# A change to a kernel

A Trainium2 kernel in raw Bass. Each change is traced through the code before it is run; then its result is given, and at the end why.

## The inputs

From the reference program:

~~~python
D_MODEL = 1024
BATCH = 1
SEQ = 256
DEPTH = 2
N_MIXERS = 2
PLE_DIM = 256
FFN_HIDDEN = ((8 * D_MODEL // 3 + 255) // 256) * 256
DA_HEADS = 8
DA_HEAD_DIM = D_MODEL // (2 * DA_HEADS)
Q_BLOCK = 128
NA_HEADS = 16
NA_HEAD_DIM = D_MODEL // NA_HEADS
GRID_W = 64
NA_KR = 8
NA_KC = 16
NORM_EPS = 1e-6
SUBLN_EPS = 1e-5
DEPTH_2 = 1
N_META = 16
D_MIX = D_MODEL
HEAD_DIM = 64
D_ATTN = D_MIX // 2
N_ATTN_HEADS = D_ATTN // HEAD_DIM
D_CONV = D_MIX - D_ATTN
N_CONV_GROUPS = D_CONV // HEAD_DIM
CONV_WIDTH = 3
D_FF = 4 * D_MODEL
EPS = 1e-5
NEG_INF = -1e30
D_IN_PROJ = 3 * D_ATTN + N_ATTN_HEADS + 3 * D_CONV
_drawn_inputs = setup_inputs
def setup_inputs(seed=0):
    out = dict(first_inputs(seed))
    for name, value in second_inputs(seed + 1).items():
        if name != "x":
            out[name + "_2"] = value
    return out
def setup_inputs(seed=0):
    import zlib
    import numpy as np
    out = dict(_drawn_inputs(seed))
    spreads = {}
    factors = {'norm_ple': 4.416,
     'da_lambda_k1': 8.0,
     'da_lambda_q2': 8.0,
     'out_norm_g_2': 3.834,
     'norm_mlp_g_2': 3.586,
     'final_norm_g_2': 2.697}
    for name, (base, spread) in spreads.items():
        noise = np.random.default_rng([zlib.crc32(name.encode()), seed]).standard_normal(out[name].shape)
        drawn = base * np.exp(spread * noise) if base else spread * noise
        out[name] = __import__('jax').numpy.asarray(drawn.astype(out[name].dtype))
    for name, factor in factors.items():
        out[name] = (out[name] * factor).astype(out[name].dtype)
    return out
~~~

## The kernel

This version passes the check below. Parts that the changes do not touch are left out, as marked.

~~~python
import math
from contextlib import ExitStack
import concourse.bass as bass
from concourse import mybir
ALU = mybir.AluOpType
ACT = mybir.ActivationFunctionType
F32 = mybir.dt.float32
F32R = mybir.dt.float32r
I32 = mybir.dt.int32
AX_X = mybir.AxisListType.X
P = 128
D = 1024
S = 256
TB = S // P
META = 16
T = META + S
KD = D // P
X0 = 64
XP = X0 + S
# ... lines 20 to 31 left out
GRID = 64
# ... lines 33 to 37 left out
        self.sem = sem
# ... lines 39 to 42 left out
def two_blocks_kernel(nc, t, out):
    ctx = ExitStack()
    with ctx:
        def sb(name, shape, dt=F32):
            return ctx.enter_context(nc.sbuf_tensor(name, shape, dt))
# ... lines 48 to 63 left out
        PARTS = [("q", 0), ("k", 0), ("v", 0), ("k", 1), ("v", 1), ("q", 2), ("k", 2), ("v", 2), ("q", 3), ("k", 3), ("v", 3)]
        first = {}
        ffn_shape = {}
        for l in range(LAYERS):
# ... lines 68 to 81 left out
            for j in range(n_it + 1):
                if j < n_it:
                    first["up", l, j] = len(units)
# ... lines 85 to 99 left out
        for kh in range(2):
# ... lines 101 to 104 left out
        for j in range(n_it + 1):
            if j < n_it:
                first["up", 2, j] = len(units)
                add_cols(t["w_ff1_2"][0], j * 512)
            if j >= 1:
                first["down", 2, j - 1] = len(units)
                add_rows(t["w_ff2_2"][0], 4 * (j - 1))
                add_rows(t["w_ff2_2"][0], 4 * (j - 1) + 2)
        NU = len(units)
        raw = sb("raw", [P, RAW, UNIT])
        wh = sb("wh", [P, RING, UNIT], F32R)
# ... lines 116 to 123 stand in the diff
        k_reg = kb_reg[:, 0:2176]
        b_reg = kb_reg[:, 2176:2176 + 16 * NEAR]
        v_reg = sb("v_reg", [P, 2048])
        ah = sb("ah", [P, 1024], F32R)
        al = sb("al", [P, 1024], F32R)
        p_in = sb("p_in", [P, 512])
        prob = sb("prob", [P, 3, 512])
        pt = sb("pt", [P, 2, 512])
        ident = sb("ident", [P, P])
# ... lines 133 to 143 left out
        x_last = sb("x_last", [P, KD, 2 * META], F32R)
# ... lines 145 to 151 left out
        gain_rows = sb("gain_rows", [KD, P])
        gain_cols = sb("gain_cols", [P, KD])
        bias_q = sb("bias_q", [P, 16])
        bias_q8 = sb("bias_q8", [P, 8])
        wf_raw = sb("wf_raw", [P, KD, 8])
# ... lines 157 to 162 left out
        bank = [ctx.enter_context(nc.psum_tensor(f"bank{i}", [P, 512], F32)) for i in range(8)]
# ... lines 164 to 169 left out
        e_s = q_reg[:, 0:1024].rearrange("p (b n) -> p b n", b=TB)
        a_s = v_reg[:, 0:1024].rearrange("p (b n) -> p b n", b=TB)
# ... lines 172 to 199 left out
        diag = pt[:, 1, 0:S]
        head_g = p_in[:, :]
        wf_h = ah[:, :].rearrange("p (k m) -> p k m", k=KD)
        wf_l = al[:, :].rearrange("p (k m) -> p k m", k=KD)
# ... lines 204 to 209 left out
        def tok(b):
            return slice(X0 + b * P, X0 + (b + 1) * P)
        NORMS = ["mix0", "ffn0", "ple0", "mix1", "ffn1", "ple1", "fin1", "mix2", "ffn2", "fin2"]
# ... lines 213 to 222 left out
        for n in NORMS:
# ... lines 224 to 226 left out
            elif n != "mix2":
# ... lines 228 to 233 left out
        ITS = [(l, j, b) for l in range(3) for j in range(ffn_shape[l][0]) for b in range(2)]
# ... lines 235 to 237 left out
        s_used = sem("unit_used")
# ... lines 239 to 291 left out
        act_e = Order(sem("act_e"), ITS)
        act_a = Order(sem("act_a"), ITS)
        a_turned = Order(sem("a_turned"), [k for k in ITS if k[0] < 2])
        a_hi = Order(sem("a_hi"), ITS)
        a_lo = Order(sem("a_lo"), ITS)
        s_up2 = sem("up_blocks_done")
# ... lines 298 to 303 left out
        s_piece = [[sem(f"unit{u}_piece{k}_landed") for k in range(4)] for u in range(PIECED)]
# ... lines 305 to 350 left out
        def used(eng, u):
            eng.wait_ge(s_used, u + 1)
        def wait(eng, order, *key):
            eng.wait_ge(order.sem, order.nth(*key))
        def split_count(u):
            return 4 * (u + 1) if u < PIECED else u + 1 + 3 * PIECED
        def first_bank(c, k):
            return bank[((6, 7, 2, 3), (4, 5, 6, 7))[c][k]][:, 0:S]
        def turn_bank(name, b, c):
            if name == "att0" and c == 0:
                return bank[2 * b]
# ... lines 362 to 367 stand in the diff
        STEPS = [[]] + [[s] for s in range(8)] + [[], [8], [9], [10], [11], [], [], [12], [13]]
        TAIL = 14
        FILLS = ({14: 1, 15: 3, 16: 1, 17: 1}, {14: 2, 15: 3, 16: 3, 17: 3})
        KEPT = (3, 4)
        def part_of_slot(slot):
            return PARTS[2 + slot // 2]
        def split_end(l, slot):
            part, c = part_of_slot(slot)
            return first[part, l, c] + (LEAD[slot] if l == 0 and slot < len(LEAD) else 4)
# ... lines 377 to 389 left out
        def head_rows(half):
            return slice(64 * half, 64 * half + 64)
# ... lines 392 to 395 left out
        def _(sp):
            def load_x(c):
                cols = slice(256 * c, 256 * c + 256)
                sp.dma_start(h[:, :, cols], t["x"][0].rearrange("(b p) n -> p b n", p=P)[:, :, cols]).then_inc(s_x[c], 16)
            load_x(0)
            for i in range(NU):
# ... lines 402 to 405 left out
                if i < PIECED:
# ... lines 407 to 411 left out
                    continue
                for c0, c1, src in units[i]:
                    sp.dma_start(dst[:, :, c0:c1], src).then_inc(s_raw[i % RAW], 16)
            rows = out[0].rearrange("(b p) n -> p b n", p=P)
            sp.wait_ge(s_final[0], 2)
            sp.dma_start(rows[:, 0, :], hn[:, 0, :]).then_inc(s_store, 16)
            sp.wait_ge(s_final[1], 1)
            sp.dma_start(rows[:, 1, 0:512], hn[:, 1, 0:512]).then_inc(s_store, 16)
# ... lines 420 to 426 left out
        def _(pool):
            own = [0]
            def link(ins):
                own[0] += 1
                ins.then_inc(s_pool, 1)
                pool.wait_ge(s_pool, own[0])
# ... lines 433 to 450 left out
            for r in range(2):
                half = grid_mask[GRID * r:GRID * r + GRID, :]
                low, high = half[:, 0:GRID - KC], half[:, KC:GRID]
# ... lines 454 to 465 left out
            with nc.allow_non_contiguous_dma("biases and convolution weights, a few KB"):
# ... lines 467 to 472 left out
                for at in (0, 64):
                    pool.dma_start(bf[at:at + 8, :], t["b_f_2"].rearrange("a h -> h a")).then_inc(s_small, 16)
# ... lines 475 to 489 left out
            for n, hd in enumerate([*range(8, 16), *range(8)]):
# ... lines 491 to 494 left out
                nc.gpsimd.tensor_tensor(near[:, hd, :].rearrange("p (j c) -> p j c", c=GRID), windows,
                                        grid_mask[:, :].unsqueeze(1).to_broadcast([P, 6, GRID]),
                                        ALU.add).then_inc(s_near, 1)
# ... lines 498 to 504 left out
            wait(pool, act_a, 1, ffn_shape[1][0] - 1, 1)
# ... lines 506 to 528 left out
            for half in range(2):
                rows = head_rows(half)
                pool.wait_ge(s_qcopied, half + 1)
# ... lines 532 to 534 left out
                wait(pool, q_scaled, 2, half)
            for half in range(2):
                rows = head_rows(half)
                pool.wait_ge(s_kcopied, half + 1)
# ... lines 539 to 541 left out
                wait(pool, k_ready, 2, half)
        @block.scalar
        def _(act):
            own = [0]
            split = [0]
            def link(ins):
                own[0] += 1
                ins.then_inc(s_act, 1)
                act.wait_ge(s_act, own[0])
            def split_to(n):
                while split[0] < min(n, NU):
# ... lines 553 to 556 left out
                    nc.scalar.activation(wh[:, i % RING, :], raw[:, i % RAW, :], ACT.Copy).then_inc(s_hi, 1)
# ... lines 558 to 568 left out
            def turn_hi(name, b, c):
# ... lines 570 to 572 left out
                nc.scalar.activation(xh[:, 4 * c:4 * c + 4, tok(b)],
                                     turn_bank(name, b, c)[:, :].rearrange("p (k s) -> p k s", k=4),
                                     ACT.Copy, scale=sub_col[:, 0:1] if name == "att0" else 1.0).then_inc(turned_hi.sem, 1)
# ... lines 576 to 582 left out
            def split_block(u, k):
                act.wait_ge(s_piece[u][k], 16)
                nc.scalar.activation(wh[:, u, 512 * k:512 * k + 512], raw[:, u, 512 * k:512 * k + 512],
                                     ACT.Copy).then_inc(s_hi, 1)
            act.dma_start(gain_rows[:, :], t["norm_mix"][0].rearrange("(k p) -> k p", p=P)).then_inc(s_gain_first, 16)
            act.wait_ge(s_gturned, 1)
            nc.scalar.activation(gain_cols[:, :], bank[5][:, 0:KD], ACT.Copy).then_inc(s_gcols, 1)
# ... lines 590 to 611 left out
            def spread_root(name, src):
# ... lines 613 to 615 left out
                nc.scalar.activation(r_cols[:, META:T], src[:, 0:S], ACT.Copy).then_inc(r_ready.sem, 1)
            spread_root("mix0", bank[4])
            def exponentials(l, s):
# ... lines 619 to 628 left out
                else:
# ... lines 630 to 632 left out
                    if b == 1:
                        link(ins)
                        flat = prob_2(s, 384)
                        ins = nc.scalar.activation(flat[:, T:T + META], flat[:, S:T], ACT.Copy)
                    ins.then_inc(exped.sem, 1)
            def copy_turned(l, i):
# ... lines 639 to 644 left out
                nc.scalar.activation(pt[:, i % 2, 0:n], bank[6][:, 0:n], ACT.Copy).then_inc(p_copied.sem, 1)
# ... lines 646 to 658 left out
            def hold_values(n):
                wait(act, valued, 1, 4 * n + 3)
                nc.scalar.activation(o_hold[:, n, :], bank[7][:, :], ACT.Copy).then_inc(o_held.sem, 1)
            def heads_hi(n):
# ... lines 663 to 668 left out
                nc.scalar.activation(xh[:, 2 * n:2 * n + 2, X0:XP], src.rearrange("p (g s) -> p g s", g=2),
                                     ACT.Copy).then_inc(turned_hi.sem, 1)
            def values_out(g):
                wait(act, valued, 0, 4 * g + 3)
                nc.scalar.activation(hn[:, :, 256 * g:256 * g + 256],
                                     bank[7][:, :].rearrange("p (b n) -> p b n", b=TB), ACT.Copy).then_inc(o_out0.sem, 1)
            def value_squares(g, blocks=(0, 1)):
# ... lines 676 to 681 left out
                for b in blocks:
                    for m in range(2):
                        at, col = P * (2 * b + m), 4 * b + 2 * (g % 2) + m
                        ins = nc.scalar.activation(head_junk[:, at:at + P], hn[:, b, P * (2 * g + m):P * (2 * g + m + 1)],
# ... lines 686 to 688 left out
            def last_values(b):
                wait(act, valued, 0, 14 + b)
                nc.scalar.activation(hn[:, b, 768:1024], bank[7 - 3 * b][:, 256 * b:256 * b + 256],
                                     ACT.Copy).then_inc(o_out0.sem, 1)
# ... lines 693 to 719 left out
            def feed_forward(l):
                n_it, kt, dn = ffn_shape[l]
                name = f"ffn{l}"
                for j in range(n_it):
                    u = first["up", l, j]
                    if j == 0:
                        squares_and_turns(f"wo{l}", name, 0)
                        squares_and_turns(f"wo{l}", name, 1)
                    split_to(u + 2 + 3)
                    if l == 2:
                        for i in range(2):
                            if i == 0:
                                act.wait_ge(s_up2, 3 * j + 2)
                            else:
# ... lines 734 to 741 stand in the diff
                            if j >= 1:
                                used(act, first["down", 2, j - 1] + i)
                            nc.scalar.activation(ah[:, 512 * i:512 * i + 512], a_s[:, i, :],
                                                 ACT.Copy).then_inc(a_hi.sem, 1)
                        continue
                    for b in range(TB):
                        if j == 0:
                            wait(act, rooted, name)
                        if b == 0:
# ... lines 751 to 753 left out
                        ins = nc.scalar.activation(e_s[:, b, 0:256], up_bank(j, b)[:, 0:256], ACT.Tanh,
                                                   scale=r_half[:, LATER.index(name), b:b + 1])
                        ins.then_inc(act_e.sem, 1)
                    split_to(u + 2 + (dn if j else 0) + 3)
                    for b in range(TB):
                        wait(act, a_turned, l, j, b)
                        nc.scalar.activation(ah[:, 0:256 * kt].rearrange("p (k s) -> p k s", s=S)[:, :, b * P:(b + 1) * P],
                                             bank[6 + b][:, 0:kt * P].rearrange("p (k s) -> p k s", s=P),
                                             ACT.Copy).then_inc(a_hi.sem, 1)
                split_to(first["down", l, n_it - 1] + dn + 3)
            for l in range(LAYERS):
# ... lines 765 to 772 left out
                def head_norms(c, b):
                    wait(act, head_root, c)
                    for m in range(4):
                        dst = hn[:, b, 512 * c + P * m:512 * c + P * (m + 1)]
                        at = 8 * c + 4 * b + m
                        ins = nc.scalar.activation(dst, dst, ACT.Copy, scale=hst[:, at:at + 1])
                    ins.then_inc(heads0.sem, 1)
                def v_copy(c):
                    used(act, first["v", 0, c])
                    cols = slice(256 * c, 256 * c + 256)
                    for b in range(TB):
                        ins = nc.scalar.activation(v_s[:, b, cols], part_bank("v", c)[:, S * b:S * b + S], ACT.Copy,
# ... lines 785 to 791 left out
                def emb_to_hi():
                    wait(act, emb_turned, l)
                    nc.scalar.activation(ah[:, 512:1024], bank[6][:, :], ACT.Copy).then_inc(emb_hi.sem, 1)
# ... lines 795 to 797 left out
                for slot, steps in enumerate(STEPS):
# ... lines 799 to 810 left out
                    if l == 0 and slot == META_SLOT:
                        wait(act, turned, "meta", 0, 0)
                        nc.scalar.activation(xh[:, :, X0 - META:X0], bank[6][:, 0:P].rearrange("p (k s) -> p k s", k=KD),
                                             ACT.Copy).then_inc(turned_hi.sem, 1)
# ... lines 815 to 834 left out
                def pp_out(b):
# ... lines 836 to 841 left out
                    for n in range(2):
                        ins = nc.scalar.activation(pp[:, b, 512 * n:512 * n + 512], pp_bank(b, n)[:, :], ACT.Copy, scale=0.5)
# ... lines 844 to 850 left out
                for n in range(2):
# ... lines 852 to 875 left out
                    if l == 1:
                        for b in range(TB):
                            wait(act, normed, "fin1", b, n)
                            at = 2 * T + 512 * (2 * n + b)
# ... lines 880 to 888 left out
            nc.scalar.activation(x_last[:, :, 0:META], xh[:, :, XP - META:XP].bitcast(F32), ACT.Copy).then_inc(s_last, 1)
# ... lines 890 to 892 left out
            for half in range(2):
                rows = head_rows(half)
# ... lines 895 to 901 left out
            for half in range(2):
                rows = head_rows(half)
# ... lines 904 to 912 left out
            nc.scalar.activation(kx[64:72, 0:8:2, :], f_c[64:72, :].unsqueeze(1).to_broadcast([8, 4, T]),
                                 ACT.Copy).then_inc(s_kcum, 1)
# ... lines 915 to 929 left out
            for i in range(2):
                act.wait_ge(s_ynormed, i + 1)
                nc.scalar.activation(xh[:, 4 + 2 * i:6 + 2 * i, X0:XP], y_s[:, 2 * i:2 * i + 2, :],
                                     ACT.Copy).then_inc(turned_hi.sem, 1)
# ... lines 934 to 946 left out
        def _(pe):
            def unit(u):
                pe.wait_ge(s_lo, split_count(u))
                return wh[:, u % RING, :], wl[:, u % RING, :]
# ... lines 951 to 973 left out
            def tokens_unit(u, kh, banks, name, first_kh, last_kh, cols=(tok(0), tok(1)), signal=None, fine=False):
                w_hi, w_lo = (w.rearrange("p (k n) -> p k n", k=4) for w in unit(u))
                for b, c in enumerate(cols):
# ... lines 977 to 993 left out
                    if b == len(cols) - 1:
                        ins.then_inc(s_used, 1)
# ... lines 996 to 998 left out
            def features_unit(u, kh, dst, shared, cols, name, fine=False, free=None, signal=None):
                w_hi, w_lo = (w.rearrange("p (k n) -> p k n", k=4) for w in unit(u))
                for b in range(TB):
                    need(name, b, kh)
                for m in range(4):
                    if free and kh == 0:
                        free(m)
                    cleared = shared and m % 2 == 1
                    for k in range(4):
                        ins = three(dst(m), (w_hi[:, k, m * P:(m + 1) * P], w_lo[:, k, m * P:(m + 1) * P]),
                                    x_of(4 * kh + k, cols), kh == 0 and k == 0 and not cleared,
                                    kh == 1 and k == 3)
                    if m == 3:
                        ins.then_inc(s_used, 1)
                    elif signal and kh == 1:
                        ins.then_inc(signal, 1)
                    if fine or m % 2 == 1:
                        yield
# ... lines 1017 to 1028 left out
            def first_pair(cols):
                for kh in range(2):
                    w_hi, w_lo = (w[:, kh, :].rearrange("p (k n) -> p k n", k=4) for w in (wh, wl))
                    for k in range(4):
                        wait(pe, first_lo, kh, k)
                        pe.wait_ge(s_lo, 4 * kh + k + 1)
                        for m in range(4):
                            ins = three(pair(0)(m), (w_hi[:, k, m * P:(m + 1) * P], w_lo[:, k, m * P:(m + 1) * P]),
# ... lines 1037 to 1039 left out
                    ins.then_inc(s_used, 1)
# ... lines 1041 to 1043 left out
            def spread_root(name, dst):
                wait(pe, diag_ready, name)
                pe.wait_ge(s_ident, 3)
                nc.tensor.matmul(dst[:, 0:S], ones[:, :], diag, start=True, stop=True).then_inc(r_spread.sem, 1)
            def pair(first_bank):
                return lambda m: bank[first_bank + m // 2][:, 256 * (m % 2):256 * (m % 2) + 256]
            def score(l, s):
                if s < 16:
                    g, b = s // 2, s % 2
                    if l < 2:
# ... lines 1054 to 1058 left out
                        for m in range(2):
                            half = slice(64 * m, 64 * m + 64)
                            ins = nc.tensor.matmul(bank[4 + m][:, S * b:S * b + S], q_t[half, g, b * P:(b + 1) * P],
                                                   k_t[half, g, :], start=True, stop=True)
# ... lines 1063 to 1073 left out
            def apply(l, s):
                i = s - 2
                if 0 <= i < 16:
# ... lines 1077 to 1084 left out
                    if l < 2:
                        for m in range(1 if l == 0 else 2):
                            for kb in range(2):
                                cols = slice(256 * m + P * kb, 256 * m + P * kb + P)
# ... lines 1089 to 1094 left out
                if 0 <= i < 16 and not (l == 1 and i % 2 == 0):
# ... lines 1096 to 1103 left out
                    elif (l, i) == (1, 13):
                        wait(pe, shifted, 1, 15)
                    elif (l, i) == (0, 13):
                        wait(pe, shifted, 0, 15)
                    elif i % GROUP[l] == 0 and i:
# ... lines 1109 to 1115 left out
                    elif l == 1:
                        for kb in range(2):
                            for m in range(2):
                                dst = value_bank(i // 4)[64 * m:64 * m + 64, S * (g % 2):S * (g % 2) + S]
# ... lines 1120 to 1130 left out
                    score(l, s)
                    score(l, s + 1)
                apply(l, s)
            def feed_forward_2(up_2):
                n_it, kt, dn = ffn_shape[2]
                first_unit(up_2(0, 0), "ffn2", (1, 2))
                run(up_2(0, 1))
                for b in range(TB):
                    for c in range(2):
# ... lines 1140 to 1148 stand in the diff
                        for d in range(dn):
                            down_part(j, d, 0, False)
                            down_part(j, d, 1, False)
                for b in range(TB):
                    for d in range(dn):
                        down_part(n_it, d, b, d == dn - 1)
            def down_part(j, d, b, last):
                w_hi, w_lo = (w.rearrange("p (k n) -> p k n", k=2) for w in unit(first["down", 2, j - 1] + d))
                wait(pe, a_lo, 2, j - 1, d)
                for n in range(2):
                    for k in range(2):
                        cols = slice(S * (2 * d + k) + b * P, S * (2 * d + k) + (b + 1) * P)
                        ins = three(bank[2 * b + n][:, :], (ah[:, cols], al[:, cols]),
                                    (w_hi[:, k, 512 * n:512 * n + 512], w_lo[:, k, 512 * n:512 * n + 512]),
                                    j == 1 and d == 0 and k == 0, last and k == 1)
                        if (b, n, k) == (1, 1, 1):
                            ins.then_inc(s_used, 1)
                        elif last and k == 1:
                            ins.then_inc(summed.sem, 1)
            def feed_forward(l):
                n_it, kt, dn = ffn_shape[l]
                name = f"ffn{l}"
                def a_turn(j, b):
                    wait(pe, act_a, l, j, b)
                    if j >= 1:
                        wait(pe, a_lo, l, j - 1, b)
                    for k in range(kt):
                        ins = nc.tensor.transpose(bank[6 + b][:, k * P:(k + 1) * P],
# ... lines 1177 to 1184 stand in the diff
                                       fine=(j, kh) == (0, 0))
                if l == 2:
                    return feed_forward_2(up_2)
                for b in range(TB):
                    wait(pe, added, f"wo{l}", 0, b)
                first_unit(up(0, 0), name, (1, 4))
                run(up(0, 1))
                for j in range(1, n_it + 1):
                    if j < n_it:
                        if j >= 2:
                            for b in range(TB):
                                wait(pe, act_a, l, j - 1, b)
                        run(up(j, 0))
# ... lines 1198 to 1200 left out
                        run(up(j, 1))
                    for d in range(dn):
                        w_hi, w_lo = (w.rearrange("p (k n) -> p k n", k=2) for w in unit(first["down", l, j - 1] + d))
# ... lines 1204 to 1207 left out
                        for at, (b, k, n) in enumerate(parts):
                            if d == 0:
                                wait(pe, a_lo, l, j - 1, b)
                            cols = slice(S * (2 * d + k) + b * P, S * (2 * d + k) + (b + 1) * P)
                            ins = three(bank[2 * b + n][:, :], (ah[:, cols], al[:, cols]),
                                        (w_hi[:, k, 512 * n:512 * n + 512], w_lo[:, k, 512 * n:512 * n + 512]),
                                        j == 1 and d == 0 and k == 0, last and k == 1)
                            if at == 7:
                                ins.then_inc(s_used, 1)
                            elif last and k == 1:
                                ins.then_inc(summed.sem, 1)
                            if j == n_it - 1 and d == dn - 1 and at % 4 == 3:
                                a_turn(j, b)
                            elif j < n_it and d == dn - 1 and at == 7:
                                a_turn(j, 0)
                                a_turn(j, 1)
            def meta_turn():
                wait(pe, normed, "meta", 0, 0)
                for k in range(KD):
# ... lines 1227 to 1232 left out
            for l in range(LAYERS):
                mix = f"mix{l}"
                if l == 0:
                    pe.wait_ge(s_gain_first, 16)
                    nc.tensor.transpose(bank[5][:, 0:KD], gain_rows[:, :], ident[0:KD, 0:KD]).then_inc(s_gturned, 1)
# ... lines 1238 to 1242 left out
                x_cols = slice(X0, XP)
                def quarter(part, c):
                    u = first[part, l, c]
                    dst = part_bank(part, c)
                    at = PARTS.index((part, c))
                    if at >= 3:
                        before, bc = PARTS[max(at - 4, 0)]
                        wait(pe, {"q": q_ready, "k": k_ready, "v": v_ready}[before], l, bc)
                    hi_lo = (wh[:, u % RING, :], wl[:, u % RING, :]) if u < PIECED else unit(u)
                    w_hi, w_lo = (w.rearrange("p (k n) -> p k n", k=KD) for w in hi_lo)
                    for i in range(2):
                        half = slice(S * i, S * i + S)
                        for k in range(KD):
                            if u < PIECED and i == 0 and k % 2 == 0:
                                pe.wait_ge(s_lo, 4 * u + k // 2 + 1)
                            if part == "v":
                                if l > 0:
                                    need(mix, i, k // 4)
                                ins = three(dst[:, half], x_of(k, tok(i)), (w_hi[:, k, :], w_lo[:, k, :]),
                                            i == 0 and k == 0, k == KD - 1)
                            else:
                                ins = three(dst[:, half], (w_hi[:, k, i * P:(i + 1) * P], w_lo[:, k, i * P:(i + 1) * P]),
                                            x_of(k, x_cols), i == 0 and k == 0, k == KD - 1)
                        if i == 1:
                            ins.then_inc(s_used, 1)
                        yield
# ... lines 1269 to 1271 left out
                else:
                    first_unit(features_unit(u, 0, pair(0), True, x_cols, mix, fine=True), mix, (1, 2))
                    run(features_unit(u + 1, 1, pair(0), True, x_cols, mix))
# ... lines 1275 to 1279 left out
                def emb_turn():
                    pe.wait_ge(s_emb, 16 * (l + 1))
                    for b in range(TB):
                        for k in range(2):
                            ins = nc.tensor.transpose(bank[6][:, S * k + b * P:S * k + (b + 1) * P],
# ... lines 1285 to 1336 left out
                w_hi, w_lo = (w.rearrange("p (k n) -> p k n", k=2) for w in unit(first["pp", l]))
                for b in range(TB):
# ... lines 1339 to 1346 left out
                    ins.then_inc(pp_done.sem if b == 0 else s_used, 1)
# ... lines 1348 to 1409 left out
            for at, _ in enumerate(tokens_unit(first["wo", 2], 0, (bank[0], bank[2]), "att2", 0, 1, fine=True)):
                if at == 4:
                    for i in range(2):
                        pe.wait_ge(s_ysq, i + 1)
                        for b in range(TB):
                            for m in (2 * i, 2 * i + 1):
                                for half in range(2):
                                    at = b * P + 64 * half
# ... lines 1418 to 1438 left out
        def _(dve):
            own = [0]
            split = [0]
            def link(ins):
                own[0] += 1
                ins.then_inc(s_dve, 1)
                dve.wait_ge(s_dve, own[0])
# ... lines 1446 to 1452 left out
            def inv_root(y, x, signal=None):
                rows, n = x.shape
# ... lines 1455 to 1518 left out
            def add_scale(stage, name, done):
                for n in range(2):
                    for b in range(TB):
                        done(n, b)
                        half = (slice(None), b, slice(512 * n, 512 * n + 512))
                        nc.vector.tensor_tensor(h[half], h[half], bank[2 * b + n][:, :], ALU.add).then_inc(added.sem, 1)
# ... lines 1525 to 1529 left out
            def last_rows(done):
                for b in range(TB):
                    for n in range(2):
                        done(n, b)
                        half = (slice(None), b, slice(512 * n, 512 * n + 512))
                        nc.vector.scalar_tensor_tensor(out=h[half], in0=bank[2 * b + n][:, :],
                                                       scalar=r_sq[:, LATER.index("ffn2"), b:b + 1], in1=h[half],
                                                       op0=ALU.mult, op1=ALU.add).then_inc(added.sem, 1)
                        wait(dve, added, "dn2", n, b)
                        scale_half("fin2", b, n)
                    at = 4 * NORMS.index("fin2") + 2 * b
# ... lines 1541 to 1596 left out
            def norm(i):
# ... lines 1598 to 1601 left out
                for m in range(2):
                    at = slice(256 * m, 256 * m + 256)
                    ins = nc.vector.tensor_scalar(prob[:, i % 3, at], prob[:, i % 3, at], r_[:, m:m + 1], None, ALU.mult)
                ins.then_inc(mixed.sem, 1)
            def heads_lo(n):
                wait(dve, turned_hi, "att1", n % 2, n // 2)
                src = o_hold[:, n, :] if n < 2 else value_bank(n)[:, :]
                at = (slice(None), slice(2 * n, 2 * n + 2), slice(X0, XP))
                nc.vector.tensor_tensor(xl[at], src.rearrange("p (g s) -> p g s", g=2), xh[at].bitcast(F32),
# ... lines 1611 to 1640 left out
            def head_roots(c):
# ... lines 1642 to 1644 left out
                link(nc.vector.tensor_scalar(m, m, 1.0 / (P * g2), EPS_HEAD / g2, ALU.mult, ALU.add))
# ... lines 1646 to 1652 left out
            def head_sums(g):
                wait(dve, head_sq, 2, g)
                for b in range(TB):
                    at = 8 * b + 4 * g
                    ins = nc.vector.tensor_reduce(hst_m[:, at:at + 4],
                                                  head_s[:, b, 256 * g:256 * g + 256].rearrange("p (h d) -> p h d", h=4),
                                                  AX_X, ALU.add)
                link(ins)
            def attention_heads():
                link(nc.vector.tensor_scalar(hst_m[:, :], hst_m[:, :], 1.0 / 64, EPS_2, ALU.mult, ALU.add))
# ... lines 1663 to 1670 left out
            def conv_roots():
                dve.wait_ge(s_ysum, 1)
                for b in range(TB):
                    ins = nc.vector.tensor_scalar(hst_m[:, 8 * b:8 * b + 8], bank[4][:, 8 * b:8 * b + 8], r_sq64[:, b:b + 1],
                                                  EPS_2, ALU.mult, ALU.add)
# ... lines 1676 to 1682 left out
            def feed_forward(l):
                n_it, kt, dn = ffn_shape[l]
                name = f"ffn{l}"
                i_ = LATER.index(name)
                for j in range(n_it):
                    u = first["up", l, j]
                    if j == 0:
                        turns_lo(name, 1)
                        late_roots(name, EPS if l < 2 else EPS_2, 0.5 if l < 2 else 1.0)
                    split_to(u + 2 + (1 if j == 0 else 3))
# ... lines 1693 to 1702 stand in the diff
                            cols = slice(512 * i, 512 * i + 512)
                            nc.vector.tensor_tensor(al[:, cols], a_s[:, i, :], ah[:, cols].bitcast(F32),
                                                    ALU.subtract).then_inc(a_lo.sem, 1)
                        continue
                    for b in range(TB):
                        wait(dve, act_e, l, j, b)
                        if l < 2:
                            link(nc.vector.scalar_tensor_tensor(out=e_s[:, b, 256:512], in0=e_s[:, b, 0:256], scalar=1.0,
                                                                in1=up_bank(j, b)[:, 0:256], op0=ALU.add, op1=ALU.mult))
                            nc.vector.scalar_tensor_tensor(out=a_s[:, b, 0:256], in0=e_s[:, b, 256:512],
                                                           scalar=r_sq[:, i_, b:b + 1], in1=up_bank(j, b)[:, 256:512],
                                                           op0=ALU.mult, op1=ALU.mult).then_inc(act_a.sem, 1)
                    split_to(u + 2 + (dn if j else 0) + 3)
                    for b in range(TB):
                        wait(dve, a_hi, l, j, b)
                        v = (slice(None), slice(None), slice(b * P, (b + 1) * P))
                        nc.vector.tensor_tensor(al[:, 0:256 * kt].rearrange("p (k s) -> p k s", s=S)[v],
                                                bank[6 + b][:, 0:kt * P].rearrange("p (k s) -> p k s", s=P),
                                                ah[:, 0:256 * kt].bitcast(F32).rearrange("p (k s) -> p k s", s=S)[v],
                                                ALU.subtract).then_inc(a_lo.sem, 1)
# ... lines 1723 to 1733 left out
            def gained_lo(c, k):
                wait(dve, first_hi, c, k)
                at = 4 * c + k
                nc.vector.scalar_tensor_tensor(out=xl[:, at, X0:XP], in0=first_bank(c, k), scalar=gain_cols[:, at:at + 1],
                                               in1=xh[:, at, X0:XP].bitcast(F32), op0=ALU.mult,
                                               op1=ALU.subtract).then_inc(first_lo.sem, 1)
            def split_block(u, k):
                at = slice(512 * k, 512 * k + 512)
                dve.wait_ge(s_hi, 4 * u + k + 1)
                nc.vector.tensor_tensor(wl[:, u, at], raw[:, u, at], wh[:, u, at].bitcast(F32),
# ... lines 1744 to 1761 left out
            def lambda_sums():
                dve.wait_ge(s_lamv, 64)
                for m in range(2):
                    ins = nc.vector.tensor_tensor_reduce(out=lam_out, in0=lams[:, 2 * m, :], in1=lams[:, 2 * m + 1, :],
                                                         scale=1.0, scalar=0.0, op0=ALU.mult, op1=ALU.add,
# ... lines 1767 to 1770 left out
            def meta_norm():
                wait(dve, sumsq, "meta", 0, 0)
                dve.wait_ge(s_meta, 32)
                link(nc.vector.tensor_scalar(stat[0:META, 40:41], stat[0:META, 40:41], EPS_2, None, ALU.add))
# ... lines 1775 to 1777 left out
            for l in range(LAYERS):
                def over_rms(dst, g, src):
                    return nc.vector.tensor_tensor(dst[:, g:g + 2, :], src[:, :].rearrange("p (g s) -> p g s", g=2),
                                                   r_cols[:, META:T].unsqueeze(1).to_broadcast([P, 2, S]), ALU.mult)
                def q_over_rms(c):
                    used(dve, first["q", l, c] + (1 if c == 0 else 0))
                    wait(dve, r_ready, f"mix{l}")
                    for i in range(2 if c == 0 else 1):
# ... lines 1786 to 1789 left out
                        else:
                            ins = nc.vector.scalar_tensor_tensor(out=q_t[:, g:g + 2, :],
                                                                 in0=src[:, :].rearrange("p (g s) -> p g s", g=2),
                                                                 scalar=HEAD_SCALE,
                                                                 in1=r_cols[:, META:T].unsqueeze(1).to_broadcast([P, 2, S]),
                                                                 op0=ALU.mult, op1=ALU.mult)
                    ins.then_inc((q_ready if l == 0 else q_scaled).sem, 1)
                def k_out(c):
                    used(dve, first["k", l, c])
                    ins = over_rms(k_t, 2 * c, part_bank("k", c))
                    if l == 1:
                        link(ins)
                        for m in range(2 * c, 2 * c + 2):
                            ins = nc.vector.tensor_scalar(k_t[:, m, :], k_t[:, m, :], bias_q[:, 8 + m:9 + m], None, ALU.add)
                    ins.then_inc(k_ready.sem, 1)
                def v_out(c):
# ... lines 1806 to 1811 left out
                    for b in range(TB):
                        at = 2 * NORMS.index("mix1") + b
# ... lines 1814 to 1829 left out
                def lambda_value():
                    lambda_sums()
                    dve.wait_ge(s_lamr, 2)
                    nc.vector.tensor_scalar(lam[:, 0:1], lam[:, 2:3], lam[:, 3:4], LAM_INIT, ALU.subtract,
                                            ALU.add).then_inc(s_lamr, 1)
# ... lines 1835 to 1840 left out
                for slot, steps in enumerate(STEPS):
# ... lines 1842 to 1855 left out
                    if l == 0 and slot == META_SLOT:
                        wait(dve, turned_hi, "meta", 0, 0)
                        nc.vector.tensor_tensor(xl[:, :, X0 - META:X0], bank[6][:, 0:P].rearrange("p (k s) -> p k s", k=KD),
                                                xh[:, :, X0 - META:X0].bitcast(F32), ALU.subtract).then_inc(turned_lo.sem, 1)
# ... lines 1860 to 1878 left out
                for n in range(2):
# ... lines 1880 to 1884 left out
                    for b in range(TB):
# ... lines 1886 to 1891 left out
                        nc.vector.tensor_tensor(h[:, b, 512 * n:512 * n + 512], h[:, b, 512 * n:512 * n + 512],
                                                prob[:, b, :], ALU.add).then_inc(added.sem, 1)
# ... lines 1894 to 1927 left out
            nc.vector.tensor_copy(x_last[:, :, META:2 * META], xl[:, :, XP - META:XP].bitcast(F32)).then_inc(s_last, 1)
# ... lines 1929 to 1938 left out
            nc.vector.tensor_scalar(f_e, f_e, 1.0, None, ALU.add).then_inc(s_f1, 1)
            dve.wait_ge(s_fl, 1)
            link(nc.vector.scalar_tensor_tensor(out=f_z, in0=f_z, scalar=0.0, in1=f_e, op0=ALU.min, op1=ALU.subtract))
            nc.vector.tensor_tensor_scan(f_c, f_one, f_z, 0.0, ALU.mult, ALU.add).then_inc(s_cum, 1)
# ... lines 1943 to 1945 left out
            def v_chunk(c):
# ... lines 1947 to 1950 left out
                rows = slice(0, 2 * META if c == 2 else P)
# ... lines 1952 to 2042 left out
~~~

## The check

Each version is built for the chip and then run in the instruction-level simulator with its race detector on. The run must end, and the outputs must be finite and agree with the reference within bounds. A version can fail by a data race, a semaphore race, a deadlock, NaN or inf, wrong values, a read of memory that it has not written, or a refusal by the build. The simulator fills memory that was never written with NaN and refuses most reads of bytes that still belong to an earlier tile.

## Change 1, to the kernel above

~~~diff
--- before.py
+++ after.py
@@ -116,8 +116,8 @@
         wl = sb("wl", [P, RING, UNIT], F32R)
         h = sb("h", [P, TB, D])
         hn = sb("hn", [P, TB, D])
-        xh = sb("xh", [P, KD, XP], F32R)
-        xl = sb("xl", [P, KD, XP], F32R)
+        x_hl = sb("x_hl", [P, 2, KD, XP], F32R)
+        xh, xl = x_hl[:, 0, :, :], x_hl[:, 1, :, :]
         gains = sb("gains", [P, 2, D])
         q_reg = sb("q_reg", [P, 2048])
         kb_reg = sb("kb_reg", [P, 2176 + 16 * NEAR])
@@ -362,6 +362,8 @@
             return bank[6 + b]
         def up_bank(j, b):
             return bank[2 * b] if j == 0 else bank[4 + b]
+        def wide_bank(m):
+            return bank[(6, 7, 4, 5)[m]][:, :]
         def pp_bank(b, n):
             return bank[4 + n] if b == 0 else bank[2 * n]
         SLOTS = 12
@@ -734,8 +736,12 @@
                                 used(act, u + 1)
                             if j >= 1:
                                 wait(act, act_a, 2, j - 1, i)
-                            nc.scalar.activation(e_s[:, i, :], bank[4 + 2 * (j % 2) + i][:, :],
-                                                 ACT.Relu).then_inc(act_e.sem, 1)
+                                for m in range(2):
+                                    ins = nc.scalar.activation(e_s[:, i, S * m:S * m + S], wide_bank(2 * i + m)[:, S:2 * S],
+                                                               ACT.Copy)
+                            else:
+                                ins = nc.scalar.activation(e_s[:, i, :], bank[4 + i][:, :], ACT.Relu)
+                            ins.then_inc(act_e.sem, 1)
                         split_to(u + 2 + (dn if j else 0) + 3)
                         for i in range(2):
                             wait(act, act_a, 2, j, i)
@@ -1140,9 +1146,6 @@
                         wait(pe, added, "wo2", c, b)
                 for j in range(1, n_it + 1):
                     if j < n_it:
-                        if j >= 2:
-                            for i in range(2):
-                                wait(pe, act_a, 2, j - 2, i)
                         run(up_2(j, 0))
                         run(up_2(j, 1))
                     if j < n_it:
@@ -1177,8 +1180,29 @@
                                                   a_s[:, b, k * P:(k + 1) * P], ident[:, :])
                     ins.then_inc(a_turned.sem, 1)
                 def up_2(j, kh):
-                    return features_unit(first["up", 2, j] + kh, kh, pair(4 + 2 * (j % 2)), True, slice(X0, XP), name,
+                    if j:
+                        return wide_unit(first["up", 2, j] + kh, kh)
+                    return features_unit(first["up", 2, j] + kh, kh, pair(4), True, slice(X0, XP), name,
                                          fine=True, signal=s_up2)
+                def wide_unit(u, kh):
+                    w_hi, w_lo = (w.rearrange("p (k n) -> p k n", k=4) for w in unit(u))
+                    j = (u - first["up", 2, 1]) // 6 + 1
+                    for m in range(4):
+                        if kh == 0 and m % 2 == 0:
+                            wait(pe, act_a, 2, j - 1, m // 2)
+                        dst = wide_bank(m)
+                        for k in range(4):
+                            rows = slice(m * P, (m + 1) * P)
+                            at = 4 * kh + k
+                            nc.tensor.matmul(dst.rearrange("p (v s) -> p v s", v=2), w_hi[:, k, rows], x_hl[:, :, at, X0:XP],
+                                             start=kh == 0 and k == 0, stop=False, skip_group_check=True)
+                            ins = nc.tensor.matmul(dst[:, 0:S], w_lo[:, k, rows], x_hl[:, 0, at, X0:XP], start=False,
+                                                   stop=kh == 1 and k == 3, skip_group_check=True)
+                        if m == 3:
+                            ins.then_inc(s_used, 1)
+                        elif kh == 1:
+                            ins.then_inc(s_up2, 1)
+                        yield
                 def up(j, kh):
                     banks = [up_bank(j, b) for b in range(TB)]
                     return tokens_unit(first["up", l, j] + kh, kh, banks, name, 0, 1, signal=up_done.sem,
@@ -1693,10 +1717,17 @@
                     if l == 2:
                         for i in range(2):
                             wait(dve, act_e, 2, j, i)
-                            if j >= 1:
-                                wait(dve, a_lo, 2, j - 1, i)
-                            nc.vector.tensor_tensor(a_s[:, i, :], e_s[:, i, :], bank[4 + 2 * (j % 2) + i][:, :],
-                                                    ALU.mult).then_inc(act_a.sem, 1)
+                            if j == 0:
+                                nc.vector.tensor_tensor(a_s[:, i, :], e_s[:, i, :], bank[4 + i][:, :],
+                                                        ALU.mult).then_inc(act_a.sem, 1)
+                                continue
+                            for m in range(2):
+                                half = e_s[:, i, S * m:S * m + S]
+                                ins = nc.vector.tensor_tensor(half, half, wide_bank(2 * i + m)[:, 0:S], ALU.add)
+                            link(ins)
+                            wait(dve, a_lo, 2, j - 1, i)
+                            nc.vector.scalar_tensor_tensor(out=a_s[:, i, :], in0=e_s[:, i, :], scalar=0.0,
+                                                           in1=e_s[:, i, :], op0=ALU.max, op1=ALU.mult).then_inc(act_a.sem, 1)
                         split_to(u + 2 + (dn if j else 0) + 3)
                         for i in range(2):
                             wait(dve, a_hi, 2, j, i)
~~~

### Trace

1. Hunks in order.
 - SBUF: `xh` and `xl`, each `[P, KD, XP]`, become two views of one `x_hl` of `[P, 2, KD, XP]`.
 - `wide_bank(m)` names banks 6, 7, 4, 5 for m = 0..3.
 - ScalarE, l == 2: for j >= 1 it copies columns S:2S of two wide banks into `e_s[:, i]`. For j == 0 it applies Relu to bank 4+i. One `act_e` increment per i either way.
 - PE `feed_forward_2`: the block that waited on `act_a, 2, j - 2, i` for j >= 2 is removed.
 - PE `up_2`: j == 0 uses `pair(4)`. j >= 1 uses the new `wide_unit`, with its own waits on `act_a`, `s_used` and `s_up2` increments.
 - VectorE, l == 2: for j >= 1 it adds columns 0:S of the wide bank into `e_s`, links, then writes `a_s` as max(e,0)*e.

2. Space and view. Two tiles of KD*XP*4 = 8*320*4 = 10240 bytes become one of 20480 bytes, so nothing grows. `x_hl[:, :, at, X0:XP]` takes partitions from dim 0, then steps 2560 elements over 2, then 256 contiguous. All of that stays within one row of the tensor. The bytes are those written under the names `xh` and `xl`. Closed by `xh, xl = x_hl[:, 0, :, :], x_hl[:, 1, :, :]`.

3. Arithmetic of `wide_unit`. The first matmul puts w_hi*x_hi into columns 0:256 and w_hi*x_lo into 256:512 of one bank, 512 fp32 = 2 KiB, the one-bank limit. The second adds w_lo*x_hi to 0:256. `start` is set at kh == 0, k == 0 only, by the matmul covering the whole bank. The Trainium skill's PSUM page says such a matmul clears the bits of the bank and sets those it writes, so the next one accumulates. Each m owns a bank, so no second group clears it. ScalarE takes the upper half and VectorE adds the lower half, so the three products are complete. Relu then square matches the old relu(x)*x. The `stop` flag covers only 0:S at the end, but `last_mm` has no effect on hardware and the group check is skipped.

4. Signals. `act.wait_ge(s_up2, 3 * j + 2)` needs three increments per j. `features_unit` gives m = 0, 1, 2 at kh == 1, and `wide_unit` gives `elif kh == 1` for m = 0, 1, 2. At j = 1 the value 5 means m = 1 finished, so banks 6 and 7 are complete when i = 0 is read. i = 1 uses `used(act, u + 1)`. The count agrees.

5. `e_s` and `a_s` reuse. ScalarE overwrites `e_s[:, i]` at j after `wait(act, act_a, 2, j - 1, i)`, and VectorE's last read of it precedes that increment. The VectorE in-place add is followed by `link(ins)` before the next op reads it; one semaphore count on the second add suffices on that in-order engine. `a_s[:, i]` is overwritten after `a_lo(2, j-1, i)`, which itself follows `a_hi`, ScalarE's read. Closed.

6. PSUM handover j = 0 to j = 1. Banks 4 and 5 are read by both engines until `act_a(2,0,0)` and `act_a(2,0,1)`. In `wide_unit` the writes of banks 4 and 5 are m = 2, 3, behind `wait(pe, act_a, 2, j - 1, 1)`. Banks 6 and 7 held the turned x; `need(name, b, kh)` in both j = 0 units covers their readers, as far as its elided body shows. No trouble if j is computed as 1.

7. How does `wide_unit` know j? `j = (u - first["up", 2, 1]) // 6 + 1`. Is the distance between successive `first["up", 2, j]` equal to 6? Per loop trip, `add_cols` supplies the up units. `up_2` uses `first + kh` for kh = 0, 1, each unit 4 k-tiles of 512 columns, so 2 units. Two `add_rows` calls follow, and `down_part` uses `first["down", 2, j - 1] + d` with `wait(pe, a_lo, 2, j - 1, d)`. `ITS` has only the last key 0 and 1, and `ah` has 1024 columns = S*4, so d is 0 or 1 and dn = 2. Since `used` requires one `s_used` count per unit, every unit must be consumed, hence the distance is 2 + 2 = 4, not 6.

8. Computed j with F = `first["up", 2, 1]`, at kh == 0 where the waits are:
 - true 1: u-F = 0, gives 1, waits `act_a(2,0,·)`. Right.
 - true 2: u-F = 4, 4//6 = 0, gives 1, waits `act_a(2,0,·)`. Needed `act_a(2,1,·)`.
 - true 3: 8//6 = 1, gives 2, waits for trip 1, needed 2.
 - true 5: 16//6 = 2, gives 3, waits for trip 2, needed 4.
 - true 7: 24//6 = 4, gives 5, waits for trip 4, needed 6.
 All keys exist, so no build error and no deadlock arises from them; the waits are too weak.

9. Does the weak wait matter? Every j >= 1 now uses the same four banks; the old code alternated 4/5 and 6/7, for which trip j-2 was enough. At true j = 2, m = 0, k = 0 PE writes bank 6 with `start`. The readers of bank 6 from trip 1 are ScalarE's Copy of `wide_bank(0)[:, S:2*S]` and VectorE's add of `wide_bank(0)[:, 0:S]`. Both finish only before `act_a(2,1,0)`, which PE has not awaited.

10. Does another wait order them? Between up(1) and up(2) PE runs down(0): it waits `a_lo(2,0,0)` and `a_lo(2,0,1)`, both posted by VectorE at the end of trip 0, before trip 1's adds. Then `unit(u)` waits `s_lo` for unit F+4. VectorE in trip 1 starts with `split_to(u + 2 + 3)` with u = F, covering units below F+5, thus F+4, before it reads the wide banks. ScalarE has the same `split_to(u + 2 + 3)` before its copies. The down(0) units F+2 and F+3 are split there too. So every semaphore PE passes is satisfiable before either read of bank 6 is issued.

11. The same at trip 2 for banks 7, 4 and 5: m = 2 waits `act_a(2,0,1)` again, while bank 4 of trip 1 is read under `act_e(2,1,1)` and `act_a(2,1,1)`. Between m = 0 and m = 2 PE does nothing but matmuls. Trips 3 to 7 repeat it.

12. Ranking. The unordered PE write against ScalarE and VectorE reads of bank 6 at j = 2 comes first and is structural: no chain of semaphores connects the reads to the write. Wrong values could follow only if timing were bad; 48 matmuls of down(0) probably let the reads finish, but the race detector asks for an order. No deadlock, uninitialised read or illegal operand was found. The forecast is a data race on the wide PSUM banks.

Verdict before the run: it fails with a data race (chance of passing: 4 in 100).

### Result

The version failed with a data race.

~~~text
PsumBankConflict: PSUM bank conflict (core 0): PE WRITE(bank6) and the earlier Activation READ(bank6) both use PSUM bank 6, partitions 0-31, and nothing orders them: the earlier instruction is Activation instruction #564 and engine PE is only synchronized with Activation instructions through #563.
Prior Instruction I-1940 : ACT Activation wait:S[act_a]>=45 out=[dt.float32@q_reg_set:[[2048, 128], [1, 256]]] in=[dt.float32@bank6_set+256:[[512, 128], [1, 256]], 0, 1, 0] func=ActivationFunctionType.Copy 
Current Instruction I-7798 :  PE Matmult wait:S[act_a]>=45 out=[dt.float32@bank6_set:[[512, 128], [1, 512]]] in=[dt.float32r@x_hl_set+64:[[5120, 128], [2560, 2], [1, 256]], dt.float32r@wh_set+4096:[[8192, 128], [1, 128]]] start_tensor_calc=True stop_tensor_calc=False tile_size=(128, 128) tile_position=(0, 0) 
~~~

## Trying a fix

Steps 7 to 9 found this. At true trip 2 the `// 6` line gives 1, so PE's matmul into bank6 waits only for `act_a` 45. Activation #564 reads bank6+256 in trip 1 behind that same 45; its release is `act_a(2, 1, 0)`, which is 47.

~~~diff
--- before.py
+++ after.py
@@ -1182,10 +1182,9 @@
                 def up_2(j, kh):
                     if j:
-                        return wide_unit(first["up", 2, j] + kh, kh)
+                        return wide_unit(j, first["up", 2, j] + kh, kh)
                     return features_unit(first["up", 2, j] + kh, kh, pair(4), True, slice(X0, XP), name,
                                          fine=True, signal=s_up2)
-                def wide_unit(u, kh):
+                def wide_unit(j, u, kh):
                     w_hi, w_lo = (w.rearrange("p (k n) -> p k n", k=4) for w in unit(u))
-                    j = (u - first["up", 2, 1]) // 6 + 1
                     for m in range(4):
                         if kh == 0 and m % 2 == 0:
~~~

With the true trip passed in, each bank pair is overwritten only after `act_a(2, j - 1, m // 2)`, which follows ScalarE's copy and VectorE's linked add. That increment needs only earlier PE work, so the later wait should close no cycle. Counts and space stay unchanged. The remaining risk is a fault in a later trip that the early stop hid, or one resting on left-out lines. Chance of passing: 90 in 100.

The patched version passed the check.

The passing run confirms that naming the true trip in the `act_a` wait closes the race, and it shows no second fault behind it; the patched version was not run on a chip. This cures the fault and gives up no part of the change: the wait on trip j - 1 is what reusing four banks every trip needs. A divisor of 4 in the removed line would also do, but rests on the unit layout.

## Why change 1 failed

A PE write to a PSUM bank, whether or not it clears the bank, needs a semaphore chain from every read of the same bank and quadrant in the earlier trip; the rule comes from the code and the message. Before the change, `pair(4 + 2 * (j % 2))` alternated the banks, and the wait on `act_a, 2, j - 2, i` covered their last reads.

On a chip nothing orders the pair either. The Trainium skill's PSUM page says that a TensorE write and a ScalarE read of one bank and quadrant at the same time raise `PSUM_COLLISION`; an early write would also replace unread sums. Whether they overlap in time there was not tested.

The trace in hindsight. The forecast before the run was right. Steps 7 and 8 decided it, with spacing 4 against divisor 6; step 10 then showed that `a_lo` and `s_lo` bring PE nothing later than trip 0 and the splits. The message's #563 is likely the split of unit F+4, which `split_to(u + 2 + 3)` issues before the Copy.

One detail of step 10 is false: "The down(0) units F+2 and F+3 are split there too". With u = F-2, the second `split_to(u + 2 + (dn if j else 0) + 3)` of trip 0 already reaches F+3 and so covers F+2; only F+3 and F+4 are left for trip 1. The conclusion stands, since both splits precede the reads of bank 6.

The spacing in step 7 is inferred from use, since the body of `add_cols` is left out, and step 6 leans on the unprinted `need`. In step 12 the "48 matmuls of down(0)" recounts as 16 calls of `three`, times 3 only if its left-out body issues three products; that the reads probably finish in time is a guess.

The patched version's pass closes, for the simulator, the doubts on the `x_hl` view, the bank's accumulation flags and the `s_up2` count.

To carry over. When a change makes every trip reuse the same PSUM banks and computes a wait's trip index from a unit number, count the real spacing of those units per trip and evaluate the index for trips 1, 2 and 3. Then check whether any other wait still covers the last reads of the bank.
